# A change to a kernel

A Trainium2 kernel in Tile for eight cores. Each change is traced through the code before it is run; then its result is given, and at the end why.

## The inputs

From the reference program:

~~~python
D_MODEL = 1024
BATCH = 1
SEQ = 256
DEPTH = 2
EPS = 1e-6
GM_WIDTH = 512
GM_GROUPS = 4
GM_GROUP_DIM = GM_WIDTH // GM_GROUPS
GM_CHUNK = 128
SSM_INNER = 1024
SSM_HEAD_DIM = 64
SSM_HEADS = SSM_INNER // SSM_HEAD_DIM
SSM_GROUPS = 2
SSM_STATE = 128
SSM_CONV = 4
SSM_CONV_DIM = SSM_INNER + 2 * SSM_GROUPS * SSM_STATE
SSM_CHUNK = 128
DA_HEADS = 4
DA_HEAD_DIM = 64
DA_V_DIM = 2 * DA_HEAD_DIM
DA_QK_WIDTH = DA_HEADS * 2 * DA_HEAD_DIM
DA_WIDTH = DA_HEADS * DA_V_DIM
ROPE_DIM = DA_HEAD_DIM // 4
ROPE_THETA = 500000.0
Q_BLOCK = 128
N_BRANCH = 3
IN_SIZES = (GM_WIDTH, GM_WIDTH, SSM_INNER, SSM_CONV_DIM, SSM_HEADS, DA_QK_WIDTH, DA_QK_WIDTH, DA_WIDTH, N_BRANCH * D_MODEL)
IN_DIM = sum(IN_SIZES)
FFN_DIM = 2816
FFN_CONV = 3
kernel_name = 'hybrid_gmlp_ssd_diffattn_block'
~~~

## The kernel

This version passes the check below. Parts that the changes do not touch are left out, as marked.

~~~python
import contextlib
import math
import numpy as np
import ml_dtypes
import concourse.bass as bass
from concourse import mybir
AF = mybir.ActivationFunctionType
ALU = mybir.AluOpType
BF = mybir.dt.bfloat16
F32 = mybir.dt.float32
EPS = 1e-6
L = 2
GROUPS = [list(range(8))]
GC = 0.7978845608028654
def input_shard_spec():
    return {}
def _consts():
    U = np.triu(np.ones((128, 128), np.float32))
    ident = np.eye(128, dtype=np.float32)
    pos = np.arange(256, dtype=np.float32)
    inv = (1.0 / (500000.0 ** (np.arange(0, 16, 2, dtype=np.float32) / 16))).astype(np.float32)
    ang = pos[:, None] * inv[None, :]
    cos, sin = np.cos(ang).astype(np.float32), np.sin(ang).astype(np.float32)
    tab = np.concatenate([cos, cos, -sin, sin], axis=1).reshape(2, 128, 32).transpose(1, 0, 2).reshape(128, 64)
    negL = (U - 1.0) * 1e30
# ... lines 26 to 29 left out
    hi = bf(tab)
    return np.concatenate([hi, bf(tab - hi.astype(np.float32)), bf(ident), bf(U), bf(negL)], axis=1), bf(mask.reshape(256, 256)), tab
def kernel(tc, ins, outs):
    nc = tc.nc
    ins = {k: v[tuple(slice(None) for _ in v.shape)] for k, v in ins.items()}
    V, S, G, T = nc.vector, nc.scalar, nc.gpsimd, nc.tensor
    X = mybir.AxisListType.X
# ... lines 37 to 39 left out
    cf_d = nc.inline_tensor(cf_np, name="cf32")
    pid = nc.sync.partition_id()
    own = nc.tensor.partition_id() % 2
    grp4 = nc.vector.partition_id() // 4 * 4
    with contextlib.ExitStack() as es:
        pool = es.enter_context(tc.sbuf_pool(name="sb", bufs=1))
        wk = es.enter_context(tc.sbuf_pool(name="wk", bufs=1))
        pp = es.enter_context(tc.psum_pool(name="ps", bufs=7))
        pr_ = es.enter_context(tc.psum_pool(name="psr", bufs=1))
        def ps(shape, dt=F32):
            return pp.tile(shape, dt, name="p", tag="p")
        def sb(shape, dt, name, bufs=1):
            return wk.tile(shape, dt, name=name, tag=name, bufs=bufs)
        def P(shape, dt, name, tag=None):
            return pool.tile(shape, dt, name=name, tag=tag) if tag else pool.tile(shape, dt, name=name)
        def bcast(src):
            return src.partition_broadcast(128)
        sd = nc.sync.dma_start
        x_in = ins["x"]
# ... lines 59 to 63 left out
        ident, Ub, negL, ones = (cbt[:, 128 * i:128 * i + 128] for i in range(1, 5))
# ... lines 65 to 74 left out
        prw = P([1, 1164], BF, "prw")
        def row(a, n, src, eng=None):
            (eng or nc.sync).dma_start(out=prw[0:1, a:a + n].rearrange("o (l c) -> o l c", l=L), in_=src.partition_broadcast(1))
        row(0, 128, ins["da_q_norm_g"], nc.gpsimd)
        row(128, 128, ins["da_k_norm_g"], nc.gpsimd)
        nc.gpsimd.dma_start(out=prw[0:1, 640:1152].rearrange("o (l v c) -> o l v c", l=L, v=4), in_=ins["da_lambda"].partition_broadcast(1))
        row(384, 256, ins["da_subln_g"], nc.gpsimd)
        cw = P([128, 2, L, 4], BF, "cw")
        brow = P([1, L, 2, 128], BF, "brow")
        gws = P([128, L, 128], BF, "gws")
        def win_tiles(l):
            return dict(wt=P([128, 8, 578], BF, f"wt{l}"),
                        wx=P([128, 8, 128], BF, f"wx{l}", "wx"), wz=P([128, 8, 128], BF, f"wz{l}", "wz"),
                        wg=P([128, 8, 384], BF, f"wg{l}", "wg"))
        def load_win(l, W, params, what):
            w = ins["w_in"][l].rearrange("(k p) c -> p k c", p=128)
            def d(o, off, n, pieces):
                st = 8 // pieces
                for i in range(pieces):
                    sd(out=o[:, st * i:st * i + st], in_=w[:, st * i:st * i + st, bass.ds(off, n)])
            hd = (pid // 2) * 128
            wt, wx, wg = W["wt"], W["wx"], W["wg"]
            bco = (pid % 4) // 2 * 256 + pid // 4 * 128 + (pid % 2) * 64
            par = []
            if params:
                cbv = ins["ssm_conv_b"]
                par = [
                    lambda: sd(out=tabt[:], in_=cf_d[:, bass.ds((pid % 2) * 32, 32)]),
                    lambda: sd(out=cw[0:64, 1], in_=ins["ssm_conv_w"][:, bass.ds(bco + 1024, 64), :].rearrange("l c k -> c l k")),
                    lambda: sd(out=cw[64:128, 1], in_=ins["ssm_conv_w"][:, bass.ds(bco + 1024, 64), :].rearrange("l c k -> c l k")),
                    lambda: sd(out=brow[:, :, 1, 0:64], in_=cbv[:, bass.ds(bco + 1024, 64)].partition_broadcast(1)),
                    lambda: row(1152, 4, ins["ssm_dt_bias"][:, bass.ds(pid * 2, 2)]),
                    lambda: row(1156, 4, ins["ssm_a_log"][:, bass.ds(pid * 2, 2)]),
                    lambda: sd(out=maskt, in_=mk_d[bass.ds((pid % 2) * 128, 128), :]),
                    lambda: sd(out=cw[:, 0], in_=ins["ssm_conv_w"][:, bass.ds(pid * 128, 128), :].rearrange("l c k -> c l k")),
                    lambda: sd(out=brow[:, :, 0], in_=cbv[:, bass.ds(pid * 128, 128)].partition_broadcast(1)),
                    lambda: row(256, 128, ins["gm_v_norm_g"][:, bass.ds(pid * 64, 64)]),
                    lambda: row(1160, 4, ins["ssm_d"][:, bass.ds(pid * 2, 2)]),
                    lambda: sd(out=rows2[0:2, :], in_=ins["ssm_norm_g"][:, bass.ds(pid * 128, 128)]),
                    lambda: sd(out=rows2[2:4, :], in_=ins["gm_b_s"][:, bass.ds(pid // 2, 1), :].rearrange("l o t -> (l o) t")),
                    lambda: sd(out=gws[:], in_=ins["gm_w_s"][:, bass.ds(pid // 2, 1), :, :].rearrange("l o t s -> t (l o) s")),
                ]
            def p(n=1):
                for _ in range(n):
                    if par:
                        par.pop(0)()
            pieces = dict(
                k=lambda: d(wt[:, :, 0:128], hd + 4112, 128, 1),
                d=lambda: d(wt[:, :, 128:130], pid * 2 + 3584, 2, 1),
                e=lambda: d(wt[:, :, 130:194], bco + 3072, 64, 1),
                q=lambda: d(wt[:, :, 194:322], hd + 3600, 128, 1),
                v=lambda: d(wt[:, :, 322:450], hd + 4624, 128, 1),
                m=lambda: (d(wt[:, :, 450:514], pid * 64 + 512, 64, 1), d(wt[:, :, 514:578], pid * 64, 64, 1)),
                x=lambda: d(wx[:, :, 0:128], pid * 128 + 2048, 128, 1),
                z=lambda: d(W["wz"][:], pid * 128 + 1024, 128, 1),
                a=lambda: d(wg[:, :, 0:128], pid * 128 + 5136, 128, 1),
                b=lambda: d(wg[:, :, 128:256], pid * 128 + 6160, 128, 1),
                c=lambda: d(wg[:, :, 256:384], pid * 128 + 7184, 128, 1),
            )
            for ch in what:
                if ch == ".":
                    p()
                else:
                    pieces[ch]()
            p(len(par))
        def br_tiles(l):
            return (P([128, 8, 128], BF, f"wa{l}"), P([128, 4, 128], BF, f"wc{l}"), P([128, 8, 128], BF, f"wb{l}"), P([128, 1024], BF, f"wo{l}"))
        def load_wa(l):
            cs = bass.ds(pid * 128, 128)
            sd(out=br[l][0][0:64], in_=ins["w_branch_a"][l].rearrange("(k p) c -> p k c", p=64)[:, :, cs])
        def dup_wa(l):
            sd(out=br[l][0][64:128], in_=br[l][0][0:64])
# ... lines 147 to 155 left out
        def load_wo(l):
            cs = bass.ds(pid * 128, 128)
            for i in range(2):
                ks = slice(512 * i, 512 * i + 512)
                sd(out=br[l][3][:, ks], in_=ins["w_out"][l, cs, ks])
        def ffn_tiles(l):
            return P([128, 8, 2, 352], BF, f"wup{l}", "wup"), P([128, 3, 1024], BF, f"wd{l}", "wd")
        def load_up(l, qs, n):
            u = ins["ffn_w_up"][l].rearrange("(k p) c -> p k c", p=128)
            for q in qs:
                for gv in range(2):
                    sd(out=ff[l][0][:, n * q:n * q + n, gv, :], in_=u[:, n * q:n * q + n, bass.ds(pid * 352 + gv * 2816, 352)])
        def load_down(l, js):
            wd, dn = ff[l][1], ins["ffn_w_down"][l]
            for j in js:
                m = 128 if j < 2 else 96
                sd(out=wd[0:m, j, :], in_=dn[bass.ds(pid * 352 + 128 * j, m), :])
        win, br, ff = [None, None], [None, None], [None, None]
        win[0] = win_tiles(0)
        load_win(0, win[0], True, "k.de...q..v.m.x..z.a....c.")
        x32 = P([32, 1024], BF, "x32", "of")
        br[0] = br_tiles(0)
        fcw = P([128, L, 2, 3, 3], BF, "fcw")
        fcb = P([128, L, 2, 3], BF, "fcb")
        fw = ins["ffn_conv_w"].rearrange("l (g c) k -> l g c k", g=2)
        fb = ins["ffn_conv_b"].rearrange("l (g c) -> l g c", g=2)
        def load_fconv(l):
            for gv in range(2):
                sd(out=fcw[:, l, gv, 0:2, :], in_=fw[l, gv, bass.ds(pid * 352, 256), :].rearrange("(j p) k -> p j k", p=128))
                sd(out=fcw[0:96, l, gv, 2, :], in_=fw[l, gv, bass.ds(pid * 352 + 256, 96), :])
                sd(out=fcb[:, l, gv, 0:2], in_=fb[l, gv, bass.ds(pid * 352, 256)].rearrange("(j p) -> p j", p=128))
                sd(out=fcb[0:96, l, gv, 2:3], in_=fb[l, gv, bass.ds(pid * 352 + 256, 96)].unsqueeze(1))
        ff[0] = ffn_tiles(0)
        NS = 16
# ... lines 190 to 207 left out
        bufs = [b] * L
# ... lines 209 to 212 left out
        E = mybir.EngineType
        cc = es.enter_context(tc.collective(replica_groups=GROUPS, shared_outs=shared, sems=NS * L))
        es.enter_context(tc.manual_schedule(engines={E.PE, E.Activation, E.DVE, E.Pool, E.SP}))
        def gather(dst, src, sem, pat="R P F -> S P R F"):
            inc = cc.remote_dma_broadcast_einops(dst, src, remote_sem=sem, repeat=pat)
            return lambda: cc.wait_inc(sem, inc, acquire=[dst])
        def a2a(dst, src, sem):
            inc = cc.remote_dma_broadcast_einops(dst, src, remote_sem=sem, rearrange="R P S F -> S P R F")
            return lambda: cc.wait_inc(sem, inc, acquire=[dst])
# ... lines 222 to 239 left out
        def act_rsqrt(out, in_, n, shape, name):
            t = sb(shape, F32, "rl_" + name)
            S.activation(t[:], in_, AF.Ln, bias=epst[:, 0:1], scale=1.0 / n)
            S.activation(out, t[:], AF.Exp, scale=-0.5)
        def pool_rsqrt(out, ss, eps):
            t = sb([128, 2], F32, "prt", bufs=2)[:, 0:ss.shape[1]]
            G.tensor_scalar(out=t, in0=ss[:], scalar1=eps, scalar2=None, op0=ALU.add)
            G.tensor_tensor(out=out[:], in0=t, in1=mhalf[:, 0:ss.shape[1]], op=ALU.pow)
        def warm(n):
            if n == 0:
                return
            p = ps([128, 512])
            for _ in range(n):
                T.matmul(p[:], lhsT=ident, rhs=cbt[:, 128:640], start=True, stop=True)
# ... lines 254 to 267 left out
        V.scalar_tensor_tensor(out=junk[:, 1, :], in0=xt[:, 1, :], scalar=1.0, in1=xt[:, 1, :], op0=ALU.mult, op1=ALU.mult, accum_out=ss0[:, 1:2])
# ... lines 269 to 276 left out
        V.tensor_scalar(out=pbs[:, 0:128], in0=ppr[:, 0:128], scalar1=0.125, scalar2=None, op0=ALU.mult)
# ... lines 278 to 292 left out
        def setup_rope(l):
            for u in range(3):
                qi = 0 if u == 2 else 1
                A = pbs[:].rearrange("p (q l d) -> p q l d", q=2, l=L)[:, qi, l]
# ... lines 297 to 304 left out
        G.tensor_tensor(out=tabs[:], in0=cbt[:, 0:64], in1=cbt[:, 64:128], op=ALU.add)
# ... lines 306 to 310 left out
        vgh = P([128, L, 64], F32, "vgh")
        gbh = P([128, L], F32, "gbh")
# ... lines 313 to 316 left out
        sgf = P([128, L, 128], F32, "sgf")
        diag = P([128, L, 2, 4, 128], BF, "diag")
        nlam = P([128, L], F32, "nlam")
        gwT = P([128, L, 128], BF, "gwT")
# ... lines 321 to 323 left out
        def setup_conv(i):
            V.tensor_scalar(out=cwf[:, i], in0=cw[:, i], scalar1=0.5, scalar2=None, op0=ALU.mult)
            if i == 0:
                V.tensor_scalar(out=browh[:, :, 0], in0=brow[:, :, 0], scalar1=0.5, scalar2=None, op0=ALU.mult)
            else:
                V.tensor_scalar(out=browh[:, :, 1].rearrange("o l (d c) -> o l d c", d=2), in0=brow[:, :, 1, 0:64].unsqueeze(2).to_broadcast([1, L, 2, 64]), scalar1=0.5, scalar2=None, op0=ALU.mult)
            setup_diag(0, i)
        def setup_diag(l, i):
            for k in range(4):
                V.tensor_scalar(out=diag[:, l, i, k, :], in0=ident, scalar1=cwf[:, i, l, k:k + 1], scalar2=None, op0=ALU.mult)
        def setup_dt():
            p = ps([128, 8])
            T.matmul(p[:], lhsT=onesrow[0:1, 0:128], rhs=prw[0:1, 1152:1160], start=True, stop=True)
            V.tensor_copy(dtbf[:].rearrange("p l h -> p (l h)"), p[:, 0:4])
            S.activation(aneg[:].rearrange("p l h -> p (l h)"), p[:, 4:8], AF.Exp)
# ... lines 339 to 354 left out
        def setup_sgf(q):
            V.tensor_copy(nlam[:], q[:, 0:L])
            for l in range(L):
                V.tensor_scalar(out=sgf[:, l], in0=q[:, L + 128 * l:L + 128 + 128 * l], scalar1=(1.0 - lam_init[l]) * math.sqrt(128.0), scalar2=None, op0=ALU.mult)
        def setup_misc():
            p = ps([128, 128])
            T.matmul(p[:], lhsT=onesrow[0:1, 0:128], rhs=prw[0:1, 256:384], start=True, stop=True)
            V.tensor_scalar(out=vgh[:].rearrange("p l c -> p (l c)"), in0=p[:], scalar1=0.5 * math.sqrt(512.0), scalar2=None, op0=ALU.mult)
        def setup_gw(l):
            pw = ps([128, 128], BF)
            T.transpose(pw[:], gws[:, l, :], ident)
            V.tensor_tensor(out=gwT[:, l, :], in0=pw[:], in1=Ub, op=ALU.mult)
        def sum_norm_send(bufs2, waits, rscale, xc, gcol, B, sems, fill, xname, ld, extra=None):
            x1 = sb([128, 8, 32], F32, xname)
            sq = sb([128, 8, 32], BF, "nsq")
# ... lines 370 to 394 left out
        def hold(eng, bit):
            if eng is S:
                S.copy(bit, onesrow[0:1, 0:1])
            else:
                V.memset(bit, 0.0)
# ... lines 400 to 415 left out
        def layer(l, xc, wait_h, hooks, late, holds, loads):
            sems = cc.sems[NS * l:NS * l + NS]
            B = bufs[l]
            W = win[l]
# ... lines 420 to 436 left out
            vg = sb([128, 2, 256], BF, "vg")
# ... lines 438 to 477 left out
            S.activation(qsq[:, 2, :], pq[:], AF.Square)
            S.copy(qk[:, 2, :], pq[:])
            S.activation(nab[:], nab[:], AF.Ln, bias=1.0)
            for g in (slice(0, 4), slice(4, 6)):
                V.tensor_reduce(out=qss[:, g], in_=qsq6[:, g], axis=X, op=ALU.add)
                G.tensor_tensor(out=qb[:, g, 0:8], in0=qk6[:, g, 8:16], in1=rB[:, g, 0:8], op=ALU.mult)
                G.tensor_tensor(out=qb[:, g, 8:16], in0=qk6[:, g, 0:8], in1=rB[:, g, 8:16], op=ALU.mult)
                V.tensor_tensor(out=qm[:, g], in0=qk6[:, g], in1=rA[:, g], op=ALU.mult)
            if l == 1:
                S.copy(vg[:, 0, :], pv[0][:])
            act_rsqrt(qrs[:], qss[:], 64, [128, 6], "q")
            xb = sb([128, 131], BF, "xbp")
            S.copy(xb[:], pxc[:])
            V.tensor_tensor(out=qm[:, :, 0:16], in0=qm[:, :, 0:16], in1=qb[:], op=ALU.add)
            for g in (slice(0, 4), slice(4, 6)):
                V.tensor_tensor(out=qr6[:, g], in0=qm[:, g], in1=qrs[:, g].unsqueeze(2).to_broadcast([128, g.stop - g.start, 64]), op=ALU.mult)
            S.preload_act_table_set("exp_and_others")
            dt = sb([128, 4], F32, "dt")
            V.scalar_tensor_tensor(out=dt[:], in0=d4, scalar=0.0, in1=nab[:], op0=ALU.max, op1=ALU.add)
            dta = sb([128, 4], F32, "dta")
            V.scalar_tensor_tensor(out=dta[:].rearrange("p (c h) -> p c h", c=2), in0=dt[:].rearrange("p (c h) -> p c h", c=2), scalar=-1.0, in1=aneg[:, l, :].unsqueeze(1).to_broadcast([128, 2, 2]), op0=ALU.mult, op1=ALU.mult)
            dhl = sb([128, 2, 4], BF, "dhl")
            V.tensor_copy(dhl[:, 0, :], dta[:])
            V.tensor_tensor(out=dhl[:, 1, :], in0=dta[:], in1=dhl[:, 0, :], op=ALU.subtract)
            V.tensor_copy(vg[:, 1, :], pv[1][:])
            if l == 0:
                setup_sgf(pnl)
                setup_conv(0)
            xbc0 = sb([128, 256], BF, "xbc0")
            xs0 = sb([128, 256], BF, "xs0")
            pcvb = ps([128, 128])
            T.matmul(pcvb[:], lhsT=browh[:, l, 1, :], rhs=onesrow[:, 0:128], start=True, stop=False)
            for j in range(4):
                T.matmul(pcvb[:], lhsT=diag[:, l, 1, j, :], rhs=xb[:, j:j + 128], start=False, stop=(j == 3))
            xp = ps([128, 256])
            def xproj(a, b):
                for k in range(a, b):
                    T.matmul(xp[:], lhsT=wx[:, k, :], rhs=h[:, k, :], start=(k == 0), stop=(k == 7))
            pqt = ps([128, 3, 128], BF)
            for u in range(3):
                T.transpose(pqt[:, u, :], qr[:, u, :], ident)
            xproj(0, 8)
            qT = sb([128, 3, 128], BF, "qT")
            S.copy(qT[:], pqt[:])
            if l == 0:
                S.copy(vg[:, 0, :], pv[0][:])
            thb = sb([128, 128], BF, "thb")
            S.activation(thb[:], pcvb[:], AF.Tanh)
            bcx = sb([128, 128], BF, "bcx", bufs=2)
            V.scalar_tensor_tensor(out=bcx[:], in0=thb[:], scalar=1.0, in1=pcvb[:], op0=ALU.add, op1=ALU.mult)
            w_bc = gather(B["bc"][:], bcx[:], sems[14 if l == 1 else 10])
            gq = sb([128, 2, 128], F32, "gq")
            G.tensor_tensor(out=gq[:], in0=gin, in1=gin, op=ALU.mult)
            G.tensor_scalar(out=gq[:], in0=gq[:], scalar1=GC * 0.044715, scalar2=GC, op0=ALU.mult, op1=ALU.add)
            G.tensor_tensor(out=gq[:], in0=gq[:], in1=gin, op=ALU.mult)
            psc = [ps([128, 256]), ps([128, 256])]
            for m in range(2):
                T.matmul(psc[m][:], lhsT=ident, rhs=maskt, start=True, stop=False)
            for m in range(2):
                r = slice(64 * m, 64 * m + 64)
                T.matmul(psc[m][:], lhsT=qT[r, 2, :], rhs=qT[r, 0:2, :].rearrange("p c t -> p (c t)"), start=False, stop=True, tile_position=(64 * m, 0))
            S.copy(xbc0[:], xp[:])
            pz = ps([128, 256])
            def zproj(a, b):
                for k in range(a, b):
                    T.matmul(pz[:], lhsT=wz[:, k, :], rhs=h[:, k, :], start=(k == 0), stop=(k == 7))
            tg = sb([128, 3, 256], BF, "tg")
            pg = [None] * 3
            def gate(i, a=0, b=8):
                if a == 0:
                    pg[i] = ps([128, 256])
                for k in range(a, b):
                    T.matmul(pg[i][:], lhsT=wg[:, k, 128 * i:128 * i + 128], rhs=h[:, k, :], start=(k == 0), stop=(k == 7))
            def gate_tanh(i):
                S.activation(tg[:, i, :], pg[i][:], AF.Tanh, scale=0.5)
            pap = ps([128, 132])
            pac, po = pap[:, 128:132], pap[:, 0:128]
            for i in range(2):
                T.matmul(pac, lhsT=Ub, rhs=dhl[:, i, :], start=(i == 0), stop=(i == 1))
            prow = pr_.tile([128, 4, 128], F32, name="prow", tag="prow")
# ... lines 558 to 561 left out
            Pm = sb([128, 2, 256], BF, "Pm")
            sm = sb([128, 2], F32, "sm")
            for m in range(2):
                V.tensor_reduce(out=nmx[:, m:m + 1], in_=psc[m][:], axis=X, op=ALU.max, negate=True)
            for m in range(2):
                S.activation(Pm[:, m, :], psc[m][:], AF.Exp, bias=nmx[:, m:m + 1], accum_out=sm[:, m:m + 1])
            pcv = ps([128, 256])
            T.matmul(pcv[:], lhsT=browh[:, l, 0, :], rhs=onesrow[:], start=True, stop=False)
            for j in range(4):
                sh = 3 - j
                T.matmul(pcv[:, sh:256], lhsT=diag[:, l, 0, j, :], rhs=xbc0[:, 0:256 - sh], start=False, stop=(j == 3))
            zproj(0, 8)
            nacs = sb([128, 4], F32, "nacs")
            V.tensor_scalar(out=nacs[:], in0=pac, scalar1=-1.0, scalar2=None, op0=ALU.mult)
            S.activation(gq[:], gq[:], AF.Tanh)
            uv = sb([128, 2, 128], F32, "uv")
            V.scalar_tensor_tensor(out=uv[:], in0=gq[:], scalar=1.0, in1=gin, op0=ALU.add, op1=ALU.mult)
            holds[0]()
            rsm = sb([128, 2], F32, "rsm")
            dg = sb([128, 2, 128], BF, "dg")
            V.reciprocal(rsm[:], sm[:])
            V.tensor_scalar(out=dg[:, 0, :], in0=ident, scalar1=rsm[:, 0:1], scalar2=None, op0=ALU.mult)
            V.tensor_scalar(out=dg[:, 1, :], in0=ident, scalar1=rsm[:, 1:2], scalar2=nlam[:, l:l + 1], op0=ALU.mult, op1=ALU.mult)
            erow = sb([128, 2, 128], BF, "erow")
            S.activation(erow[:], prow[:, 2:4, :], AF.Exp)
            ssv = sb([128, 2], F32, "ssv", bufs=2)
            jv = sb([128, 64], F32, "jv")
            for c in range(2):
                S.activation(jv[:], uv[:, c, 0:64], AF.Square, accum_out=ssv[:, c:c + 1])
            w_st = gather(B["st"][:], ssv[:], sems[0])
            loads[0]()
            th0 = sb([128, 256], BF, "th0")
            S.activation(th0[:], pcv[:], AF.Tanh)
            ppt = ps([128, 2, 128])
            for kb in range(2):
                for m in range(2):
                    T.matmul(ppt[:, kb, :], lhsT=Pm[:, m, 128 * kb:128 * kb + 128], rhs=dg[:, m, :], start=(m == 0), stop=(m == 1))
            for i in range(4):
                T.matmul(prow[:, i, :], lhsT=ident, rhs=negL, start=False, stop=True, skip_group_check=True)
            V.scalar_tensor_tensor(out=xs0[:], in0=th0[:], scalar=1.0, in1=pcv[:], op0=ALU.add, op1=ALU.mult)
            w_bc()
            bcs = sb([128, 4, 128], BF, "bcs")
            V.tensor_copy(bcs[:], B["bc"][:, bass.ds(grp4, 4), :])
            PT = sb([128, 2, 128], BF, "PT")
            S.copy(PT[:], ppt[:])
            dec = sb([128, 4, 128], BF, "dec")
            def decay(i):
                S.activation(dec[:, i, :], prow[:, i, :], AF.Exp, bias=nacs[:, i:i + 1])
            decay(0)
            decay(1)
            hooks[0]()
            pxb = ps([128, 3, 128], BF)
            pxt, pbt = pxb[:, 0:2], pxb[:, 2]
            for c in range(2):
                T.transpose(pxt[:, c, :], xs0[:, 128 * c:128 * c + 128], ident)
            for i in range(2):
                T.transpose(pbt[:, 64 * i:64 * i + 64], bcs[0:64, i, :], ident[0:64, 0:64])
            pcb = [ps([128, 128]), ps([128, 128])]
            for i in range(2):
                for c in range(2):
                    r = slice(64 * c, 64 * c + 64)
                    T.matmul(pcb[c][:], lhsT=bcs[r, i, :], rhs=bcs[r, 2 + i, :], start=(i == 0), stop=(i == 1), tile_position=(64 * c, 0))
            for kb in range(2):
                T.matmul(po, lhsT=PT[:, kb, :], rhs=va[:, kb, :], start=(kb == 0), stop=(kb == 1))
            xdt = sb([128, 4, 64], BF, "xdt")
            V.tensor_tensor(out=xdt[:], in0=pxt.rearrange("p c (h d) -> p (c h) d", h=2), in1=dt[:].unsqueeze(2).to_broadcast([128, 4, 64]), op=ALU.mult)
            xde = sb([128, 2, 64], BF, "xde")
            V.tensor_tensor(out=xde[:], in0=xdt[:, 0:2, :], in1=dec[:, 0:2, 127:128].to_broadcast([128, 2, 64]), op=ALU.mult)
            poS = sb([128, 128], F32, "poS")
            S.copy(poS[:], po)
            sso = sb([128, 1], F32, "sso")
            jo = sb([128, 128], F32, "jo")
            S.activation(jo[:], poS[:], AF.Square, accum_out=sso[:, 0:1])
            btok = sb([128, 128], BF, "btok")
            S.copy(btok[:], pbt)
            decay(2)
            decay(3)
            tz = sb([128, 256], BF, "tz")
            S.activation(tz[:], pz[:], AF.Tanh, scale=0.5)
            uvg = sb([128, 2, 64], F32, "uvg")
            G.tensor_tensor(out=uvg[:], in0=uv[:, :, 0:64], in1=vgh[:, l, :].unsqueeze(1).to_broadcast([128, 2, 64]), op=ALU.mult)
            w_st()
            sst = sb([128, 2], F32, "sst")
            V.tensor_reduce(out=sst[:], in_=B["st"][:].rearrange("p r c -> p c r"), axis=X, op=ALU.add)
            rsv = sb([128, 2], F32, "rsv")
            pool_rsqrt(rsv, sst, 4 * 512 * EPS)
            vn = sb([128, 2, 64], BF, "vn")
            G.tensor_tensor(out=vn[:], in0=uvg[:], in1=rsv[:].unsqueeze(2).to_broadcast([128, 2, 64]), op=ALU.mult)
            rso = sb([128, 1], F32, "rso")
            pool_rsqrt(rso, sso, 128 * EPS)
            gate(0, 0, 4)
            hooks[1]()
            Ch = sb([128, 2, 2, 128], BF, "Ch")
            V.tensor_tensor(out=Ch[64:128], in0=erow[64:128].unsqueeze(1).to_broadcast([64, 2, 2, 128]), in1=bcs[64:128, 2:4, :].unsqueeze(2).to_broadcast([64, 2, 2, 128]), op=ALU.mult)
            MT = sb([128, 4, 128], BF, "MT")
            for c in range(2):
                V.tensor_tensor(out=MT[:, 2 * c:2 * c + 2, :], in0=dec[:, 2 * c:2 * c + 2, :], in1=pcb[c][:].unsqueeze(1).to_broadcast([128, 2, 128]), op=ALU.mult)
            zs = sb([128, 256], BF, "zs")
            V.scalar_tensor_tensor(out=zs[:], in0=tz[:], scalar=1.0, in1=pz[:], op0=ALU.add, op1=ALU.mult)
            py = ps([128, 256])
            T.matmul(py[:], lhsT=diagd[:, l, :], rhs=xs0[:], start=True, stop=False, skip_group_check=True)
            pst = ps([128, 2, 128])
            for i in range(2):
                T.matmul(pst[64:128, i, :], lhsT=btok[:, 64 * i:64 * i + 64], rhs=xde[:].rearrange("p h d -> p (h d)"), start=True, stop=True, tile_position=(0, 64), skip_group_check=True)
            prev = sb([128, 2, 2, 64], BF, "prev")
            S.copy(prev[64:128].rearrange("p i h d -> p i (h d)"), pst[64:128])
            gate(0, 4, 8)
            yo = sb([128, 2, 128], BF, "yo")
            oaS = [sb([128, 128], BF, f"oaS{i}", bufs=2) for i in range(2)]
            for hh in range(2):
                o = py[64 * hh:64 * hh + 64, :]
                tp = (0, 64 * hh)
                T.matmul(o[:, 0:128], lhsT=xdt[:, hh, :], rhs=MT[:, hh, :], start=False, stop=True, tile_position=tp, skip_group_check=True)
                T.matmul(o[:, 128:256], lhsT=xdt[:, 2 + hh, :], rhs=MT[:, 2 + hh, :], start=False, stop=False, tile_position=tp, skip_group_check=True)
                for i in range(2):
                    T.matmul(o[:, 128:256], lhsT=prev[64:128, i, hh, :], rhs=Ch[64:128, i, hh, :], start=False, stop=(i == 1), tile_position=(64, 64 * hh), skip_group_check=True)
            pm = ps([128, 2, 64])
            T.matmul(pm[:].rearrange("p c d -> p (c d)"), lhsT=gwT[:, l, :], rhs=vn[:].rearrange("p c d -> p (c d)"), start=True, stop=True)
            V.scalar_tensor_tensor(out=yo[:, 0, :], in0=poS[:], scalar=rso[:, 0:1], in1=sgf[:, l, :], op0=ALU.mult, op1=ALU.mult)
            V.scalar_tensor_tensor(out=yo[:, 1, :].rearrange("p (c d) -> p c d", c=2), in0=pm[:], scalar=gbh[:, l:l + 1], in1=uv[:, :, 64:128], op0=ALU.add, op1=ALU.mult)
            pyo = ps([128, 2, 128], BF)
            gate(2, 0, 3)
            for i in range(2):
                T.transpose(pyo[:, i, :], yo[:, i, :], ident)
            S.copy(oaS[0][:], pyo[:, 0, :])
            S.copy(oaS[1][:], pyo[:, 1, :])
            w_o = gather(B["o"][:], oaS[0][:], sems[1])
            w_ya = gather(B["ya"][:], oaS[1][:], sems[6])
            yzg = sb([128, 256], BF, "yzg", bufs=2)
            yz = sb([128, 256], BF, "yz")
            V.tensor_tensor(out=yz[:], in0=py[:], in1=zs[:], op=ALU.mult)
            V.scalar_tensor_tensor(out=yzg[:], in0=py[:], scalar=sngf[:, l:l + 1], in1=zs[:], op0=ALU.mult, op1=ALU.mult)
            w_yz = [gather(B["yz0"][:], yzg[:, 0:128], sems[2]), None]
            ysq = sb([128, 256], BF, "ysq")
            S.activation(ysq[:], yz[:], AF.Square)
            gate(2, 3, 8)
            psy = ps([128, 2])
            for c in range(2):
                T.matmul(psy[:, c:c + 1], lhsT=ysq[:, 128 * c:128 * c + 128], rhs=ones[:, 0:1], start=True, stop=True)
            ssy = sb([128, 2], F32, "ssy", bufs=2)
            S.activation(ssy[:], psy[:], AF.Identity, bias=epss[:, 0:1], scale=1.0 / 1024)
            holds[1]()
            w_sy = gather(B["sy"][:], ssy[:], sems[3])
            w_yz[1] = gather(B["yz1"][:], yzg[:, 128:256], sems[15 if l == 1 else 9])
            loads[1]()
            gate_tanh(0)
            gate_tanh(2)
            hooks[2]()
            gate(1)
            gate_tanh(1)
            S.preload_act_table_set("natural_log_exp_and_others")
            w_o()
            PC = [ps([128, 128]), ps([128, 128])]
            def branch_c(c):
                for hd in range(4):
                    T.matmul(PC[c][:], lhsT=wc[:, hd, :], rhs=B["o"][:, 2 * hd + c, :], start=(hd == 0), stop=(hd == 3))
            branch_c(0)
            w_ya()
            PA = [ps([128, 128]), ps([128, 128])]
            for k in range(8):
                for c in range(2):
                    r = slice(64 * c, 64 * c + 64)
                    T.matmul(PA[c][:], lhsT=wa[r, k, :], rhs=B["ya"][r, k, :], start=(k == 0), stop=(k == 7), tile_position=(64 * c, 0))
            maC = sb([128, 2, 128], F32, "maC")
            maA = sb([128, 2, 128], F32, "maA")
            mrg = sb([128, 2, 128], F32, "mrg")
            tgv = lambda i: tg[:, i, :].rearrange("p (c t) -> p c t", c=2)
            w_sy()
            sty = sb([128, 2], F32, "sty")
            V.tensor_reduce(out=sty[:], in_=B["sy"][:].rearrange("p r c -> p c r"), axis=X, op=ALU.add)
            wup, wd = ff[l]
            rsy = sb([128, 2], BF, "rsy")
            G.tensor_tensor(out=rsy[:], in0=sty[:], in1=mhalf[:], op=ALU.pow)
            def mix_ac(c):
                V.scalar_tensor_tensor(out=maC[:, c, :], in0=tgv(2)[:, c, :], scalar=1.0, in1=PC[c][:], op0=ALU.add, op1=ALU.mult)
                if c == 0:
                    for e in range(2):
# ... lines 739 to 868 left out
        def hook_a0():
            setup_misc()
        def hook_b0():
            setup_gw(0)
            setup_cols()
# ... lines 874 to 879 left out
        def pre_ffn(l):
            for src, dst in ((fcw, fcwf), (fcb, fcbf)):
                G.tensor_copy(dst[:, l, :, 0:2], src[:, l, :, 0:2])
                G.tensor_copy(dst[0:96, l, :, 2], src[0:96, l, :, 2])
        def late0():
            setup_diag(1, 0)
        def late1():
            pre_ffn(0)
            setup_diag(1, 1)
            G.tensor_copy(cbt[0:32, 992:1024], ident[0:32, 0:32])
            setup_rope(1)
# ... lines 891 to 898 left out
        def ld_b0():
            load_up(0, range(4), 2)
            load_down(0, (0,))
            load_fconv(0)
        def ld_c0():
            load_down(0, (1, 2))
            load_win(1, win[1], False, "kdeqvmx")
        def ld_d0():
            load_win(1, win[1], False, "za")
            load_win(1, win[1], False, "cb")
            load_wa(1)
            load_fconv(1)
        def ld_a1():
            load_branch(1)
            dup_wa(1)
            load_wo(1)
        def ld_b1():
            load_up(1, range(4), 2)
        def hold_d0():
            hold(S, win[1]["wz"][0:1, 0, 0:1])
        def hold_c0():
            hold(S, ff[0][1][0:1, 1, 0:1])
            win[1] = win_tiles(1)
        def hold_b1():
            ff[1] = ffn_tiles(1)
            hold(S, ff[1][0][0:1, 0, 0, 0:1])
# ... lines 925 to 932 left out
~~~

## The check

Each version is built for the chip and then run in the instruction-level simulator with its race detector on. The run must end, and the outputs must be finite and agree with the reference within bounds. A version can fail by a data race, a semaphore race, a deadlock, NaN or inf, wrong values, a read of memory that it has not written, or a refusal by the build. The simulator fills memory that was never written with NaN and refuses most reads of bytes that still belong to an earlier tile. Tile gives a tile its slot at its first write; tiles of one tag take their slots in the order in which the code first writes them, while other ready work may be reordered; a deadlock over slots is found when the kernel is built.

## Change 1, to the kernel above

~~~diff
--- before.py
+++ after.py
@@ -41,6 +41,7 @@
     pid = nc.sync.partition_id()
     own = nc.tensor.partition_id() % 2
     grp4 = nc.vector.partition_id() // 4 * 4
+    gpid = nc.gpsimd.partition_id()
     with contextlib.ExitStack() as es:
         pool = es.enter_context(tc.sbuf_pool(name="sb", bufs=1))
         wk = es.enter_context(tc.sbuf_pool(name="wk", bufs=1))
@@ -82,6 +83,12 @@
         cw = P([128, 2, L, 4], BF, "cw")
         brow = P([1, L, 2, 128], BF, "brow")
         gws = P([128, L, 128], BF, "gws")
+        gbco = (gpid % 4) // 2 * 256 + gpid // 4 * 128 + (gpid % 2) * 64 + 1024
+        row(1152, 4, ins["ssm_dt_bias"][:, bass.ds(gpid * 2, 2)], nc.gpsimd)
+        row(1156, 4, ins["ssm_a_log"][:, bass.ds(gpid * 2, 2)], nc.gpsimd)
+        for i in range(2):
+            nc.gpsimd.dma_start(out=cw[64 * i:64 * i + 64, 1], in_=ins["ssm_conv_w"][:, bass.ds(gbco, 64), :].rearrange("l c k -> c l k"))
+        nc.gpsimd.dma_start(out=brow[:, :, 1, 0:64], in_=ins["ssm_conv_b"][:, bass.ds(gbco, 64)].partition_broadcast(1))
         def win_tiles(l):
             return dict(wt=P([128, 8, 578], BF, f"wt{l}"),
                         wx=P([128, 8, 128], BF, f"wx{l}", "wx"), wz=P([128, 8, 128], BF, f"wz{l}", "wz"),
@@ -100,11 +107,6 @@
                 cbv = ins["ssm_conv_b"]
                 par = [
                     lambda: sd(out=tabt[:], in_=cf_d[:, bass.ds((pid % 2) * 32, 32)]),
-                    lambda: sd(out=cw[0:64, 1], in_=ins["ssm_conv_w"][:, bass.ds(bco + 1024, 64), :].rearrange("l c k -> c l k")),
-                    lambda: sd(out=cw[64:128, 1], in_=ins["ssm_conv_w"][:, bass.ds(bco + 1024, 64), :].rearrange("l c k -> c l k")),
-                    lambda: sd(out=brow[:, :, 1, 0:64], in_=cbv[:, bass.ds(bco + 1024, 64)].partition_broadcast(1)),
-                    lambda: row(1152, 4, ins["ssm_dt_bias"][:, bass.ds(pid * 2, 2)]),
-                    lambda: row(1156, 4, ins["ssm_a_log"][:, bass.ds(pid * 2, 2)]),
                     lambda: sd(out=maskt, in_=mk_d[bass.ds((pid % 2) * 128, 128), :]),
                     lambda: sd(out=cw[:, 0], in_=ins["ssm_conv_w"][:, bass.ds(pid * 128, 128), :].rearrange("l c k -> c l k")),
                     lambda: sd(out=brow[:, :, 0], in_=cbv[:, bass.ds(pid * 128, 128)].partition_broadcast(1)),
@@ -172,7 +174,7 @@
                 sd(out=wd[0:m, j, :], in_=dn[bass.ds(pid * 352 + 128 * j, m), :])
         win, br, ff = [None, None], [None, None], [None, None]
         win[0] = win_tiles(0)
-        load_win(0, win[0], True, "k.de...q..v.m.x..z.a....c.")
+        load_win(0, win[0], True, "k.deqv.m..x.z.a....c.")
         x32 = P([32, 1024], BF, "x32", "of")
         br[0] = br_tiles(0)
         fcw = P([128, L, 2, 3, 3], BF, "fcw")
@@ -488,9 +490,12 @@
             act_rsqrt(qrs[:], qss[:], 64, [128, 6], "q")
             xb = sb([128, 131], BF, "xbp")
             S.copy(xb[:], pxc[:])
+            if l == 0:
+                S.copy(vg[:, 0, :], pv[0][:])
             V.tensor_tensor(out=qm[:, :, 0:16], in0=qm[:, :, 0:16], in1=qb[:], op=ALU.add)
             for g in (slice(0, 4), slice(4, 6)):
                 V.tensor_tensor(out=qr6[:, g], in0=qm[:, g], in1=qrs[:, g].unsqueeze(2).to_broadcast([128, g.stop - g.start, 64]), op=ALU.mult)
+            V.tensor_copy(vg[:, 1, :], pv[1][:])
             S.preload_act_table_set("exp_and_others")
             dt = sb([128, 4], F32, "dt")
             V.scalar_tensor_tensor(out=dt[:], in0=d4, scalar=0.0, in1=nab[:], op0=ALU.max, op1=ALU.add)
@@ -499,10 +504,14 @@
             dhl = sb([128, 2, 4], BF, "dhl")
             V.tensor_copy(dhl[:, 0, :], dta[:])
             V.tensor_tensor(out=dhl[:, 1, :], in0=dta[:], in1=dhl[:, 0, :], op=ALU.subtract)
-            V.tensor_copy(vg[:, 1, :], pv[1][:])
             if l == 0:
                 setup_sgf(pnl)
                 setup_conv(0)
+            gq = sb([128, 2, 128], F32, "gq")
+            for c in range(2):
+                G.tensor_tensor(out=gq[:, c], in0=gin[:, c], in1=gin[:, c], op=ALU.mult)
+                G.tensor_scalar(out=gq[:, c], in0=gq[:, c], scalar1=GC * 0.044715, scalar2=GC, op0=ALU.mult, op1=ALU.add)
+                G.tensor_tensor(out=gq[:, c], in0=gq[:, c], in1=gin[:, c], op=ALU.mult)
             xbc0 = sb([128, 256], BF, "xbc0")
             xs0 = sb([128, 256], BF, "xs0")
             pcvb = ps([128, 128])
@@ -519,24 +528,31 @@
             xproj(0, 8)
             qT = sb([128, 3, 128], BF, "qT")
             S.copy(qT[:], pqt[:])
-            if l == 0:
-                S.copy(vg[:, 0, :], pv[0][:])
             thb = sb([128, 128], BF, "thb")
             S.activation(thb[:], pcvb[:], AF.Tanh)
             bcx = sb([128, 128], BF, "bcx", bufs=2)
             V.scalar_tensor_tensor(out=bcx[:], in0=thb[:], scalar=1.0, in1=pcvb[:], op0=ALU.add, op1=ALU.mult)
-            w_bc = gather(B["bc"][:], bcx[:], sems[14 if l == 1 else 10])
-            gq = sb([128, 2, 128], F32, "gq")
-            G.tensor_tensor(out=gq[:], in0=gin, in1=gin, op=ALU.mult)
-            G.tensor_scalar(out=gq[:], in0=gq[:], scalar1=GC * 0.044715, scalar2=GC, op0=ALU.mult, op1=ALU.add)
-            G.tensor_tensor(out=gq[:], in0=gq[:], in1=gin, op=ALU.mult)
             psc = [ps([128, 256]), ps([128, 256])]
             for m in range(2):
                 T.matmul(psc[m][:], lhsT=ident, rhs=maskt, start=True, stop=False)
             for m in range(2):
                 r = slice(64 * m, 64 * m + 64)
                 T.matmul(psc[m][:], lhsT=qT[r, 2, :], rhs=qT[r, 0:2, :].rearrange("p c t -> p (c t)"), start=False, stop=True, tile_position=(64 * m, 0))
+            S.activation(gq[:], gq[:], AF.Tanh)
+            uv = sb([128, 2, 128], F32, "uv")
+            V.scalar_tensor_tensor(out=uv[:], in0=gq[:], scalar=1.0, in1=gin, op0=ALU.add, op1=ALU.mult)
+            holds[0]()
             S.copy(xbc0[:], xp[:])
+            ssv = sb([128, 2], F32, "ssv", bufs=2)
+            jv = sb([128, 64], F32, "jv")
+            for c in range(2):
+                S.activation(jv[:], uv[:, c, 0:64], AF.Square, accum_out=ssv[:, c:c + 1])
+            w_st = gather(B["st"][:], ssv[:], sems[0])
+            loads[0]()
+            hooks[0]()
+            w_bc = gather(B["bc"][:], bcx[:], sems[14 if l == 1 else 10])
+            uvg = sb([128, 2, 64], F32, "uvg")
+            G.tensor_tensor(out=uvg[:], in0=uv[:, :, 0:64], in1=vgh[:, l, :].unsqueeze(1).to_broadcast([128, 2, 64]), op=ALU.mult)
             pz = ps([128, 256])
             def zproj(a, b):
                 for k in range(a, b):
@@ -544,7 +560,7 @@
             tg = sb([128, 3, 256], BF, "tg")
             pg = [None] * 3
             def gate(i, a=0, b=8):
-                if a == 0:
+                if a == 0 and i > 0:
                     pg[i] = ps([128, 256])
                 for k in range(a, b):
                     T.matmul(pg[i][:], lhsT=wg[:, k, 128 * i:128 * i + 128], rhs=h[:, k, :], start=(k == 0), stop=(k == 7))
@@ -573,10 +589,6 @@
             zproj(0, 8)
             nacs = sb([128, 4], F32, "nacs")
             V.tensor_scalar(out=nacs[:], in0=pac, scalar1=-1.0, scalar2=None, op0=ALU.mult)
-            S.activation(gq[:], gq[:], AF.Tanh)
-            uv = sb([128, 2, 128], F32, "uv")
-            V.scalar_tensor_tensor(out=uv[:], in0=gq[:], scalar=1.0, in1=gin, op0=ALU.add, op1=ALU.mult)
-            holds[0]()
             rsm = sb([128, 2], F32, "rsm")
             dg = sb([128, 2, 128], BF, "dg")
             V.reciprocal(rsm[:], sm[:])
@@ -584,62 +596,8 @@
             V.tensor_scalar(out=dg[:, 1, :], in0=ident, scalar1=rsm[:, 1:2], scalar2=nlam[:, l:l + 1], op0=ALU.mult, op1=ALU.mult)
             erow = sb([128, 2, 128], BF, "erow")
             S.activation(erow[:], prow[:, 2:4, :], AF.Exp)
-            ssv = sb([128, 2], F32, "ssv", bufs=2)
-            jv = sb([128, 64], F32, "jv")
-            for c in range(2):
-                S.activation(jv[:], uv[:, c, 0:64], AF.Square, accum_out=ssv[:, c:c + 1])
-            w_st = gather(B["st"][:], ssv[:], sems[0])
-            loads[0]()
             th0 = sb([128, 256], BF, "th0")
             S.activation(th0[:], pcv[:], AF.Tanh)
-            ppt = ps([128, 2, 128])
-            for kb in range(2):
-                for m in range(2):
-                    T.matmul(ppt[:, kb, :], lhsT=Pm[:, m, 128 * kb:128 * kb + 128], rhs=dg[:, m, :], start=(m == 0), stop=(m == 1))
-            for i in range(4):
-                T.matmul(prow[:, i, :], lhsT=ident, rhs=negL, start=False, stop=True, skip_group_check=True)
-            V.scalar_tensor_tensor(out=xs0[:], in0=th0[:], scalar=1.0, in1=pcv[:], op0=ALU.add, op1=ALU.mult)
-            w_bc()
-            bcs = sb([128, 4, 128], BF, "bcs")
-            V.tensor_copy(bcs[:], B["bc"][:, bass.ds(grp4, 4), :])
-            PT = sb([128, 2, 128], BF, "PT")
-            S.copy(PT[:], ppt[:])
-            dec = sb([128, 4, 128], BF, "dec")
-            def decay(i):
-                S.activation(dec[:, i, :], prow[:, i, :], AF.Exp, bias=nacs[:, i:i + 1])
-            decay(0)
-            decay(1)
-            hooks[0]()
-            pxb = ps([128, 3, 128], BF)
-            pxt, pbt = pxb[:, 0:2], pxb[:, 2]
-            for c in range(2):
-                T.transpose(pxt[:, c, :], xs0[:, 128 * c:128 * c + 128], ident)
-            for i in range(2):
-                T.transpose(pbt[:, 64 * i:64 * i + 64], bcs[0:64, i, :], ident[0:64, 0:64])
-            pcb = [ps([128, 128]), ps([128, 128])]
-            for i in range(2):
-                for c in range(2):
-                    r = slice(64 * c, 64 * c + 64)
-                    T.matmul(pcb[c][:], lhsT=bcs[r, i, :], rhs=bcs[r, 2 + i, :], start=(i == 0), stop=(i == 1), tile_position=(64 * c, 0))
-            for kb in range(2):
-                T.matmul(po, lhsT=PT[:, kb, :], rhs=va[:, kb, :], start=(kb == 0), stop=(kb == 1))
-            xdt = sb([128, 4, 64], BF, "xdt")
-            V.tensor_tensor(out=xdt[:], in0=pxt.rearrange("p c (h d) -> p (c h) d", h=2), in1=dt[:].unsqueeze(2).to_broadcast([128, 4, 64]), op=ALU.mult)
-            xde = sb([128, 2, 64], BF, "xde")
-            V.tensor_tensor(out=xde[:], in0=xdt[:, 0:2, :], in1=dec[:, 0:2, 127:128].to_broadcast([128, 2, 64]), op=ALU.mult)
-            poS = sb([128, 128], F32, "poS")
-            S.copy(poS[:], po)
-            sso = sb([128, 1], F32, "sso")
-            jo = sb([128, 128], F32, "jo")
-            S.activation(jo[:], poS[:], AF.Square, accum_out=sso[:, 0:1])
-            btok = sb([128, 128], BF, "btok")
-            S.copy(btok[:], pbt)
-            decay(2)
-            decay(3)
-            tz = sb([128, 256], BF, "tz")
-            S.activation(tz[:], pz[:], AF.Tanh, scale=0.5)
-            uvg = sb([128, 2, 64], F32, "uvg")
-            G.tensor_tensor(out=uvg[:], in0=uv[:, :, 0:64], in1=vgh[:, l, :].unsqueeze(1).to_broadcast([128, 2, 64]), op=ALU.mult)
             w_st()
             sst = sb([128, 2], F32, "sst")
             V.tensor_reduce(out=sst[:], in_=B["st"][:].rearrange("p r c -> p c r"), axis=X, op=ALU.add)
@@ -647,27 +605,85 @@
             pool_rsqrt(rsv, sst, 4 * 512 * EPS)
             vn = sb([128, 2, 64], BF, "vn")
             G.tensor_tensor(out=vn[:], in0=uvg[:], in1=rsv[:].unsqueeze(2).to_broadcast([128, 2, 64]), op=ALU.mult)
+            V.scalar_tensor_tensor(out=xs0[:], in0=th0[:], scalar=1.0, in1=pcv[:], op0=ALU.add, op1=ALU.mult)
+            tz = sb([128, 256], BF, "tz")
+            S.activation(tz[:], pz[:], AF.Tanh, scale=0.5)
+            ppt = ps([128, 2, 128])
+            for kb in range(2):
+                for m in range(2):
+                    T.matmul(ppt[:, kb, :], lhsT=Pm[:, m, 128 * kb:128 * kb + 128], rhs=dg[:, m, :], start=(m == 0), stop=(m == 1))
+            for i in range(4):
+                T.matmul(prow[:, i, :], lhsT=ident, rhs=negL, start=False, stop=True, skip_group_check=True)
+            hooks[1]()
+            pm = ps([128, 2, 64])
+            T.matmul(pm[:].rearrange("p c d -> p (c d)"), lhsT=gwT[:, l, :], rhs=vn[:].rearrange("p c d -> p (c d)"), start=True, stop=True)
+            PT = sb([128, 2, 128], BF, "PT")
+            S.copy(PT[:], ppt[:])
+            dec = sb([128, 4, 128], BF, "dec")
+            def decay(i):
+                S.activation(dec[:, i, :], prow[:, i, :], AF.Exp, bias=nacs[:, i:i + 1])
+            decay(0)
+            w_bc()
+            bcs = sb([128, 4, 128], BF, "bcs")
+            V.tensor_copy(bcs[:], B["bc"][:, bass.ds(grp4, 4), :])
+            pxb = ps([128, 3, 128], BF)
+            pxt, pbt = pxb[:, 0:2], pxb[:, 2]
+            for c in range(2):
+                T.transpose(pxt[:, c, :], xs0[:, 128 * c:128 * c + 128], ident)
+            zs = sb([128, 256], BF, "zs")
+            V.scalar_tensor_tensor(out=zs[:], in0=tz[:], scalar=1.0, in1=pz[:], op0=ALU.add, op1=ALU.mult)
+            for kb in range(2):
+                T.matmul(po, lhsT=PT[:, kb, :], rhs=va[:, kb, :], start=(kb == 0), stop=(kb == 1))
+            for i in range(2):
+                T.transpose(pbt[:, 64 * i:64 * i + 64], bcs[0:64, i, :], ident[0:64, 0:64])
+            pcb = [ps([128, 128]), None]
+            pg[0] = ps([128, 256])
+            py = ps([128, 256])
+            pcb[1] = ps([128, 128])
+            for i in range(2):
+                for c in range(2):
+                    r = slice(64 * c, 64 * c + 64)
+                    T.matmul(pcb[c][:], lhsT=bcs[r, i, :], rhs=bcs[r, 2 + i, :], start=(i == 0), stop=(i == 1), tile_position=(64 * c, 0))
+            yo = sb([128, 2, 128], BF, "yo")
+            oaS = [sb([128, 128], BF, f"oaS{i}", bufs=2) for i in range(2)]
+            poS = sb([128, 128], F32, "poS")
+            S.copy(poS[:], po)
+            sso = sb([128, 1], F32, "sso")
+            jo = sb([128, 128], F32, "jo")
+            S.activation(jo[:], poS[:], AF.Square, accum_out=sso[:, 0:1])
             rso = sb([128, 1], F32, "rso")
             pool_rsqrt(rso, sso, 128 * EPS)
+            decay(1)
+            btok = sb([128, 128], BF, "btok")
+            S.copy(btok[:], pbt)
+            V.scalar_tensor_tensor(out=yo[:, 1, :].rearrange("p (c d) -> p c d", c=2), in0=pm[:], scalar=gbh[:, l:l + 1], in1=uv[:, :, 64:128], op0=ALU.add, op1=ALU.mult)
             gate(0, 0, 4)
-            hooks[1]()
-            Ch = sb([128, 2, 2, 128], BF, "Ch")
-            V.tensor_tensor(out=Ch[64:128], in0=erow[64:128].unsqueeze(1).to_broadcast([64, 2, 2, 128]), in1=bcs[64:128, 2:4, :].unsqueeze(2).to_broadcast([64, 2, 2, 128]), op=ALU.mult)
-            MT = sb([128, 4, 128], BF, "MT")
-            for c in range(2):
-                V.tensor_tensor(out=MT[:, 2 * c:2 * c + 2, :], in0=dec[:, 2 * c:2 * c + 2, :], in1=pcb[c][:].unsqueeze(1).to_broadcast([128, 2, 128]), op=ALU.mult)
-            zs = sb([128, 256], BF, "zs")
-            V.scalar_tensor_tensor(out=zs[:], in0=tz[:], scalar=1.0, in1=pz[:], op0=ALU.add, op1=ALU.mult)
-            py = ps([128, 256])
+            xdt = sb([128, 4, 64], BF, "xdt")
+            V.tensor_tensor(out=xdt[:], in0=pxt.rearrange("p c (h d) -> p (c h) d", h=2), in1=dt[:].unsqueeze(2).to_broadcast([128, 4, 64]), op=ALU.mult)
+            xde = sb([128, 2, 64], BF, "xde")
+            V.tensor_tensor(out=xde[:], in0=xdt[:, 0:2, :], in1=dec[:, 0:2, 127:128].to_broadcast([128, 2, 64]), op=ALU.mult)
+            pyo = ps([128, 2, 128], BF)
+            T.transpose(pyo[:, 1, :], yo[:, 1, :], ident)
+            S.copy(oaS[1][:], pyo[:, 1, :])
+            w_ya = gather(B["ya"][:], oaS[1][:], sems[6])
+            decay(2)
+            decay(3)
             T.matmul(py[:], lhsT=diagd[:, l, :], rhs=xs0[:], start=True, stop=False, skip_group_check=True)
             pst = ps([128, 2, 128])
             for i in range(2):
                 T.matmul(pst[64:128, i, :], lhsT=btok[:, 64 * i:64 * i + 64], rhs=xde[:].rearrange("p h d -> p (h d)"), start=True, stop=True, tile_position=(0, 64), skip_group_check=True)
             prev = sb([128, 2, 2, 64], BF, "prev")
             S.copy(prev[64:128].rearrange("p i h d -> p i (h d)"), pst[64:128])
+            MT = sb([128, 4, 128], BF, "MT")
+            def mt(c):
+                V.tensor_tensor(out=MT[:, 2 * c:2 * c + 2, :], in0=dec[:, 2 * c:2 * c + 2, :], in1=pcb[c][:].unsqueeze(1).to_broadcast([128, 2, 128]), op=ALU.mult)
+            mt(0)
+            Ch = sb([128, 2, 2, 128], BF, "Ch")
+            V.tensor_tensor(out=Ch[64:128], in0=erow[64:128].unsqueeze(1).to_broadcast([64, 2, 2, 128]), in1=bcs[64:128, 2:4, :].unsqueeze(2).to_broadcast([64, 2, 2, 128]), op=ALU.mult)
+            mt(1)
+            V.scalar_tensor_tensor(out=yo[:, 0, :], in0=poS[:], scalar=rso[:, 0:1], in1=sgf[:, l, :], op0=ALU.mult, op1=ALU.mult)
             gate(0, 4, 8)
-            yo = sb([128, 2, 128], BF, "yo")
-            oaS = [sb([128, 128], BF, f"oaS{i}", bufs=2) for i in range(2)]
+            gate_tanh(0)
             for hh in range(2):
                 o = py[64 * hh:64 * hh + 64, :]
                 tp = (0, 64 * hh)
@@ -675,18 +691,10 @@
                 T.matmul(o[:, 128:256], lhsT=xdt[:, 2 + hh, :], rhs=MT[:, 2 + hh, :], start=False, stop=False, tile_position=tp, skip_group_check=True)
                 for i in range(2):
                     T.matmul(o[:, 128:256], lhsT=prev[64:128, i, hh, :], rhs=Ch[64:128, i, hh, :], start=False, stop=(i == 1), tile_position=(64, 64 * hh), skip_group_check=True)
-            pm = ps([128, 2, 64])
-            T.matmul(pm[:].rearrange("p c d -> p (c d)"), lhsT=gwT[:, l, :], rhs=vn[:].rearrange("p c d -> p (c d)"), start=True, stop=True)
-            V.scalar_tensor_tensor(out=yo[:, 0, :], in0=poS[:], scalar=rso[:, 0:1], in1=sgf[:, l, :], op0=ALU.mult, op1=ALU.mult)
-            V.scalar_tensor_tensor(out=yo[:, 1, :].rearrange("p (c d) -> p c d", c=2), in0=pm[:], scalar=gbh[:, l:l + 1], in1=uv[:, :, 64:128], op0=ALU.add, op1=ALU.mult)
-            pyo = ps([128, 2, 128], BF)
-            gate(2, 0, 3)
-            for i in range(2):
-                T.transpose(pyo[:, i, :], yo[:, i, :], ident)
+            T.transpose(pyo[:, 0, :], yo[:, 0, :], ident)
             S.copy(oaS[0][:], pyo[:, 0, :])
-            S.copy(oaS[1][:], pyo[:, 1, :])
             w_o = gather(B["o"][:], oaS[0][:], sems[1])
-            w_ya = gather(B["ya"][:], oaS[1][:], sems[6])
+            gate(2, 0, 4)
             yzg = sb([128, 256], BF, "yzg", bufs=2)
             yz = sb([128, 256], BF, "yz")
             V.tensor_tensor(out=yz[:], in0=py[:], in1=zs[:], op=ALU.mult)
@@ -694,7 +702,7 @@
             w_yz = [gather(B["yz0"][:], yzg[:, 0:128], sems[2]), None]
             ysq = sb([128, 256], BF, "ysq")
             S.activation(ysq[:], yz[:], AF.Square)
-            gate(2, 3, 8)
+            gate(2, 4, 8)
             psy = ps([128, 2])
             for c in range(2):
                 T.matmul(psy[:, c:c + 1], lhsT=ysq[:, 128 * c:128 * c + 128], rhs=ones[:, 0:1], start=True, stop=True)
@@ -704,24 +712,23 @@
             w_sy = gather(B["sy"][:], ssy[:], sems[3])
             w_yz[1] = gather(B["yz1"][:], yzg[:, 128:256], sems[15 if l == 1 else 9])
             loads[1]()
-            gate_tanh(0)
             gate_tanh(2)
             hooks[2]()
             gate(1)
             gate_tanh(1)
             S.preload_act_table_set("natural_log_exp_and_others")
-            w_o()
+            w_ya()
             PC = [ps([128, 128]), ps([128, 128])]
-            def branch_c(c):
-                for hd in range(4):
-                    T.matmul(PC[c][:], lhsT=wc[:, hd, :], rhs=B["o"][:, 2 * hd + c, :], start=(hd == 0), stop=(hd == 3))
-            branch_c(0)
-            w_ya()
             PA = [ps([128, 128]), ps([128, 128])]
             for k in range(8):
                 for c in range(2):
                     r = slice(64 * c, 64 * c + 64)
                     T.matmul(PA[c][:], lhsT=wa[r, k, :], rhs=B["ya"][r, k, :], start=(k == 0), stop=(k == 7), tile_position=(64 * c, 0))
+            def branch_c(c):
+                for hd in range(4):
+                    T.matmul(PC[c][:], lhsT=wc[:, hd, :], rhs=B["o"][:, 2 * hd + c, :], start=(hd == 0), stop=(hd == 3))
+            w_o()
+            branch_c(0)
             maC = sb([128, 2, 128], F32, "maC")
             maA = sb([128, 2, 128], F32, "maA")
             mrg = sb([128, 2, 128], F32, "mrg")
~~~

### Trace

1. The hunks in order.
   - Header: `gpid = nc.gpsimd.partition_id()`, a new Pool register value.
   - Parameters: five loads into `prw[1152:1160]`, `cw[:, 1]` and `brow[:, :, 1, 0:64]` move from SP to Pool, and five lambdas leave `par`.
   - Load string: the order of weight loads and dots changes.
   - Projection phase: both `vg` copies move up. `gq` moves up on Pool, split by `c`.
   - `uv`, `holds[0]`, `ssv`, the `st` gather, `loads[0]`, `hooks[0]` and `uvg` move ahead of `zproj`. The `bc` gather moves behind `st`.
   - `gate`: `pg[0]` is made by hand. The `vn` chain, `xs0`, `tz`, `ppt`, `hooks[1]`, `pm`, `bcs`, `pxb`, `zs`, `po`, `pcb`, `poS`, `yo[:, 1]`, `pyo`, `w_ya`, `py`, `pst`, `MT` and `Ch` are re-ordered. The 7-slot PSUM tag `p` is affected.
   - Tail: `gate_tanh(0)` comes earlier, gate 2 splits at 4, and `PA` precedes `PC[0]`.

2. Pool loads. `gbco` is `(gpid % 4) // 2 * 256 + gpid // 4 * 128 + (gpid % 2) * 64 + 1024`. Core 0 gives 1024; core 5 gives 0 + 128 + 64 + 1024 = 1216; core 7 gives 256 + 128 + 64 + 1024 = 1472. The end, 1472 + 64 = 1536, is `SSM_CONV_DIM`. `gpid * 2` reaches 14, with two heads to 16. All are in bounds and equal the old `bco + 1024`. The two `cw` loads cover partitions 0-63 and 64-127. Source and target dtypes are those of the SP copies, which could not cast; the Trainium skill's DMA page lets Pool issue plain copies. The bytes go under the same names before the context's `setup_dt` and `setup_conv` read them.

3. Does anything remain unloaded? `par` now holds 9 entries. The dots in `"k.deqv.m..x.z.a....c."` number 1+1+2+1+1+4+1 = 11, `p` pops only `if par`, and `p(len(par))` drains. Letters k d e q v m x z a c appear as before, and `b` was absent before too (its load is in lines left out). `bco` is still used by piece `e`. Nothing is lost.

4. `vg`. Layer 0 writes `vg[:, 0, :]` from `pv[0]` on ScalarE after `xb`; layer 1 keeps its earlier copy. `vg[:, 1, :]` comes from `pv[1]` after `qr6`. The matmuls into `pv` lie in left-out lines above both copies, so no printed PE line after the copy feeds them. Copy is in every activation set, so the place before the `exp_and_others` preload is harmless.

5. `gq`. Does Pool read PSUM? `gin` was already a Pool operand over a `[128, 2, 128]` shape; `gin[:, c]` only narrows it. Both halves of `gq` are written (c = 0, then 1) before `S.activation(gq[:], gq[:], AF.Tanh)`. That Tanh follows the preload, and the skill's ScalarE page lists tanh in `exp_and_others`. The chain Pool `gq`, ScalarE Tanh, VectorE `uv`, ScalarE Square goes one way, and no Pool instruction before `gq` needs `uv`.

6. Moved hooks. `uvg` reads `vgh`; in layer 0 `hook_a0` runs `setup_misc`, which writes it. New order: `hooks[0]()`, then the `bc` gather, then `uvg`: written first. `pm` reads `gwT[:, l, :]`; `hook_b0` calls `setup_gw(0)`, and `hooks[1]()` stands directly before `pm`. `gbh`, if `setup_cols` writes it (left out), is read by `yo[:, 1]` later than that hook. `diagd` is read by the `py` matmul, still after `hooks[1]()`.

7. `holds[0]` and `loads[0]` now precede `zproj`. Could a hold wait for `wz` to be released and block ScalarE? The hold on `wz` is `hold_d0`, paired by name with `ld_d0`; `hold_c0` first creates `win[1]`, so these belong to later indices. `ld_a0` is left out; `ld_a1` loads `br[1]`, whose tiles have names of their own per layer. `loads[0]()` still follows `holds[0]()`. The call list is left out, so the index mapping rests on these names.

8. Gathers. `st` uses `sems[0]`, `bc` `sems[10]` or `sems[14]`, `ya` `sems[6]`, `o` `sems[1]`; none shares a semaphore with another here. Each `w_` call stands before its reader: `w_st()` before `sst`, `w_bc()` before `bcs`, `w_ya()` before `PA`, `w_o()` before `branch_c(0)`. Can cores wait in a ring? The `st` send needs only `uv`, the `bc` send only `bcx`, and neither follows a remote wait of this phase. `ya` needs `st`; `o` needs local `po`, although queue order puts it behind `bc`. Dependencies go st, bc, ya, o on every core, without a cycle.

9. Buffer reuse across layers: `bufs = [b] * L`, so layer 1 writes the same `B["st"]`. Layer 0's read of it feeds `rsv`, `vn`, `pm`, `yo[:, 1]` and the `ya` gather, which every core waits for. `B["bc"]` feeds `bcs`, `pcb`, `py` and the `yz` sends. `B["ya"]` and `B["o"]` feed `PA` and `PC`, which feed the merge. Layer 1's sends come after those exchanges.

10. PSUM slots, by first write: `pcvb`, `pqt`, `xp`, `psc[0]`, `psc[1]`, the hook tile, `pap`: seven, if none was released. The next, `pcv`, needs one. `pcvb` goes after `bcx`, `pqt` after `qT`, and both readers stand before any wait on `pcv`. Then `pz` and `ppt`: `xp` goes after `xbc0`, and `psc` after `nmx` and `Pm`, which precede `th0`. Later tiles, with `pap`, `pz`, `ppt` live: `pw`, then any of `setup_cols` (left out), then `pm`. `pcv` goes at `xs0`, which follows `vn`'s VectorE work and needs only `st` and `th0`.

11. Next `pxb`, `pcb[0]`, `pcb[1]`, `pg[0]`. Live at `pg[0]`, worst: `pap`, `pz`, `pm`, `pxb`, both `pcb`, `pg[0]` = 7, with `ppt` gone after `PT`. The `ps()` calls for `pg[0]` and `py` stand between those of `pcb`, but a slot is taken at first write. `pyo` needs `yo[:, 1]`, which reads `pm`, so `pm` is free by then; `pz` is freed by the earlier `zs` on VectorE. Live then: `pxb`, two `pcb`, `pg[0]`, `pyo`, possibly `pap`; `py` makes 7. `pst` would be the eighth, but `poS` and the Square that frees nothing else precede `btok`.

12. Correction to step 11: only `poS` reads `po`, so `pap` goes after `poS` and the earlier `nacs`. ScalarE runs `poS`, Square, `decay(1)`, `btok`, `oaS[1]`. None needs `py` or `pst`. `btok` and `xdt` free `pxb`. At `pst` six are live: two `pcb`, `pg[0]`, `pyo`, `py`, `pst`. No slot cycle.

13. Engine cycles here. PE waits on `xde`, which needs `decay(1)`, which needs `prow` after the `negL` matmuls; these are earlier on PE. `negL` waits for `erow` to have read `prow[2:4]`, placed earlier on ScalarE. `gate_tanh(0)` waits for `gate(0, 4, 8)`, issued before the `hh` loop. `oaS[0]` behind it waits for the `pyo[:, 0]` transpose, whose `yo[:, 0]` needs `poS`, `rso` and `sgf`. All point backwards.

14. `gate`: `if a == 0 and i > 0` leaves `pg[0]` to the explicit `ps`, placed before `gate(0, 0, 4)`. k = 0 has `start`, k = 7 `stop`; gate 2 runs 0-3 then 4-7; gate 1 runs 0-7. Sums are whole.

15. `pyo` is written in two parts in one bank. `oaS[1]` reads `pyo[:, 1]` before PE transposes into `pyo[:, 0]`. Collision? `prev` follows `oaS[1]` on ScalarE, and the `hh` matmuls read `prev` before that transpose, so the read is over. These transposes accumulate nothing, so clearing bits costs nothing here. `pac` and `po` share `pap`: `nacs` precedes `PT`'s inputs on VectorE only loosely, but Tile orders accesses of two engines to one bank, and `start=True` on `po` leaves the data of `pac`.

16. `MT` via `mt(0)` and `mt(1)` reads `dec` pairs 0-1 and 2-3; decays 0 and 1 precede `xde`, 2 and 3 precede `prev`. `Ch` reads `erow` and `bcs` on partitions 64-127. `PA` before `PC[0]` changes only first-write order; three tiles live there, with `pg` and `psy` tiles read by ScalarE before. The hidden merge lines receive the same names.

17. Weighing: no fault met. The riskiest new access is `uvg` reading `vgh` early; `hooks[0]()` directly ahead closes it. The slot order around `pst` is next, closed by `btok` and `poS`. What remains uncertain is the left-out call list for holds. The forecast is a pass.

Verdict before the run: it passes the check (chance of passing: 86 in 100).

### Result

The version passed the check.

## Why change 1 passed

A near version read memory that it had not written, or went out of bounds:

~~~text
concourse.bass_interp.WorkerFailure: Worker process crashed during simulation: 5 (exit code 1), 6 (exit code 1), 8 (exit code 1)
Worker 5 raised RuntimeError: Attempt to read data for sbuf tensor vgh_290 (id: 69) accessed memory that's uninitialized
(The other workers' errors are in this exception's `raised`, and on stderr.)
~~~

From that version to this one:

~~~diff
--- before.py
+++ after.py
@@ -550,4 +550,5 @@
             w_st = gather(B["st"][:], ssv[:], sems[0])
             loads[0]()
+            hooks[0]()
             w_bc = gather(B["bc"][:], bcx[:], sems[14 if l == 1 else 10])
             uvg = sb([128, 2, 64], F32, "uvg")
@@ -614,5 +615,4 @@
             for i in range(4):
                 T.matmul(prow[:, i, :], lhsT=ident, rhs=negL, start=False, stop=True, skip_group_check=True)
-            hooks[0]()
             hooks[1]()
             pm = ps([128, 2, 64])
~~~

The easiest place to break is the early `uvg`, whose Pool multiply reads `vgh[:, l, :]`. The only printed write of `vgh` is in `setup_misc`, which `hook_a0` calls. The change carries `uvg` from far down the layer to just behind the `st` gather, and `hooks[0]()` now stands after `loads[0]()`, ahead of both the `bc` gather and `uvg`. The call list is left out, but the two runs below show that `hooks[0]` in layer 0 leads to the write of `vgh`, since moving that call alone removed the fault.

The near version had the same early `uvg`, but kept `hooks[0]()` beside `hooks[1]()`, after the `negL` matmuls. Worker 5 stopped on `vgh_290`, "accessed memory that's uninitialized". The two lines that differ only move the hook, so the message fits them directly.

The rule comes from the code and the message: a tile's first write must be written in the program ahead of its first read. A writer traced later can only be ordered after that read.

In the kernel before the change, `hooks[0]()` came right after `decay(1)`, well ahead of `uvg`. `hooks[1]()` could stay late, because `pm`, the reader of `gwT`, follows it directly.

Moving the hook also moves the PSUM tile of `setup_misc` ahead of `pap` in tag `p`; the build accepted that order.

On a chip. No chip run of this version is shown, and a pass in the simulator leaves that open.

The trace in hindsight. Step 6 decided it: it names `setup_misc` as the writer of `vgh` and the order hook, `bc` gather, `uvg`; step 17 ranks this access first, and the near run failed exactly there. The counts hold on recounting: 9 entries against 11 dots, offsets 1216 and 1472, seven tiles at `pg[0]`, six at `pst`. The pass settles, for the build and simulator, that the slot order of steps 10 to 12 does not deadlock, and that the moved `holds[0]` and `loads[0]` of step 7 do no harm. With the near run it also settles that `hooks[0]` leads to the write of `vgh`, as step 6 assumed; which hold and load stand at index 0 stays unprinted. Those steps leaned on left-out call lists, and step 3 on left-out lines for the layer 0 load of `b`.

To carry over. When a read is moved earlier in a kernel whose setup runs through hooks, find the hook that writes each operand and check that its call is still traced ahead of the read.
